# A change to a kernel

A Trainium2 kernel in raw Bass. Each change is traced through the code before it is run; then its result is given, and at the end why.

## The inputs

From the reference program:

~~~python
D_MODEL = 1024
BATCH = 1
SEQ = 512
DEPTH = 1
MEM_LEN = 256
EPS = 1e-6
POOL_WINDOWS = (2, 4, 8, 16)
POOL_GROUPS = len(POOL_WINDOWS)
POOL_GROUP_DIM = D_MODEL // 8
POOL_WIDTH = POOL_GROUPS * POOL_GROUP_DIM
MAX_WINDOW = max(POOL_WINDOWS)
SWA_HEAD_DIM = 64
SWA_HEADS = D_MODEL // SWA_HEAD_DIM
SWA_KV_HEADS = 2
SWA_GROUP = SWA_HEADS // SWA_KV_HEADS
SWA_WIDTH = SWA_HEADS * SWA_HEAD_DIM
SWA_KV_WIDTH = SWA_KV_HEADS * SWA_HEAD_DIM
WINDOW = 128
BLOCK = 128
ROPE_THETA = 10000.0
MEM_HEADS = 4
MEM_HEAD_DIM = D_MODEL // 8
MEM_WIDTH = MEM_HEADS * MEM_HEAD_DIM
N_BRANCHES = 3
IN_WIDTH = POOL_WIDTH + SWA_WIDTH + 2 * SWA_KV_WIDTH + MEM_WIDTH + N_BRANCHES * D_MODEL
PEER_HEADS = 8
N_KEYS = 128
N_EXPERTS = N_KEYS * N_KEYS
PEER_KEY_DIM = 256
PEER_HALF = PEER_KEY_DIM // 2
PEER_TOPK = 16
PEER_CHUNK = 128
NEG_INF = -1e30
kernel_name = "hybrid_pool_swa_mem_peer_block"
_drawn_inputs = setup_inputs
def setup_inputs(seed: int = 0) -> dict:
    key = jax.random.key(seed)
    ks = jax.random.split(key, 24)
    L, D = DEPTH, D_MODEL
    nrm = jax.random.normal
    x = nrm(ks[0], (BATCH, SEQ, D), jnp.float32)
    mem = nrm(ks[1], (BATCH, MEM_LEN, D), jnp.float32)
    positions = (jnp.arange(SEQ, dtype=jnp.int32)[None, :]
                 + jax.random.randint(ks[2], (BATCH, 1), 0, 1024, dtype=jnp.int32))
    return {
        "x": x,
        "mem": mem,
        "positions": positions,
        "norm1_g": 1.0 + 0.05 * nrm(ks[3], (L, D), jnp.float32),
        "mem_norm_g": 1.0 + 0.05 * nrm(ks[4], (L, D), jnp.float32),
        "w_in": nrm(ks[5], (L, D, IN_WIDTH), jnp.float32) * D ** -0.5,
        "w_pool": nrm(ks[6], (L, POOL_GROUPS, POOL_GROUP_DIM, POOL_GROUP_DIM), jnp.float32) * POOL_GROUP_DIM ** -0.5,
        "pool_scale": 1.0 + 0.1 * nrm(ks[7], (L, POOL_WIDTH), jnp.float32),
        "attn_sinks": 0.5 * nrm(ks[8], (L, SWA_HEADS), jnp.float32),
        "w_mem_kv": nrm(ks[9], (L, D, 2 * MEM_WIDTH), jnp.float32) * D ** -0.5,
        "w_branch_pool": nrm(ks[10], (L, POOL_WIDTH, D), jnp.float32) * POOL_WIDTH ** -0.5,
        "w_branch_swa": nrm(ks[11], (L, SWA_WIDTH, D), jnp.float32) * SWA_WIDTH ** -0.5,
        "w_branch_mem": nrm(ks[12], (L, MEM_WIDTH, D), jnp.float32) * MEM_WIDTH ** -0.5,
        "w_out": nrm(ks[13], (L, D, D), jnp.float32) * D ** -0.5,
        "norm2_g": 1.0 + 0.05 * nrm(ks[14], (L, D), jnp.float32),
        "peer_w_q": nrm(ks[15], (L, D, PEER_HEADS * PEER_KEY_DIM), jnp.float32) * D ** -0.5,
        "peer_sub_keys": nrm(ks[16], (L, PEER_HEADS, 2, N_KEYS, PEER_HALF), jnp.float32) * PEER_HALF ** -0.5,
        "peer_u": nrm(ks[17], (L, N_EXPERTS, D), jnp.float32) * D ** -0.5,
        "peer_v": nrm(ks[18], (L, N_EXPERTS, D), jnp.float32) * 0.5,
        "final_norm_g": 1.0 + 0.05 * nrm(ks[19], (D,), jnp.float32),
    }
def setup_inputs(seed=0):
    import zlib
    import numpy as np
    out = dict(_drawn_inputs(seed))
    spreads = {}
    factors = {'mem_norm_g': 3.722, 'attn_sinks': 8.0}
    for name, (base, spread) in spreads.items():
        noise = np.random.default_rng([zlib.crc32(name.encode()), seed]).standard_normal(out[name].shape)
        drawn = base * np.exp(spread * noise) if base else spread * noise
        out[name] = __import__('jax').numpy.asarray(drawn.astype(out[name].dtype))
    for name, factor in factors.items():
        out[name] = (out[name] * factor).astype(out[name].dtype)
    return out
~~~

## The kernel

This version passes the check below. Parts that the changes do not touch are left out, as marked.

~~~python
import math
from contextlib import ExitStack
import concourse.bass as bass
import numpy as np
from concourse import mybir
T, D, P = 512, 1024, 128
TT, KC = T // P, D // P
M = 256
MT = M // P
TD = T - P
DENSE = slice(P, T)
HEAD, WINDOW = 64, 128
POOL_WINDOWS = (2, 4, 8, 16)
PAD = max(POOL_WINDOWS)
# ... lines 15 to 17 left out
NI = NEXP // P
# ... lines 19 to 21 left out
S_K, S_V, S_VM = 0, 1, 10
S_POOL, S_KM = (2, 3, 5, 7), (4, 6, 8, 9)
POOL_BANK, KM_BANK, VM_BANK = (0, 1, 0, 1), (2, 3, 2, 0), (3, 4)
K_BANK, V_BANK, ROW_BANK = 4, 5, 7
X_PIECES = ((0, 1), (1, 2), (2, 4), (4, 6), (6, 8))
S_Q, S_QM, S_GATE = 14, 22, 26
GATE_CHUNKS = 5
GATE_BANKS, BRANCH_BANKS = (0, 2, 3), (1, 5, 4)
S_OUT = S_GATE + GATE_CHUNKS * KC
S_PQ = S_OUT + KC
S_U = S_PQ + 2 * PEER_H
S_EV = S_U + NI
# ... lines 34 to 40 stand in the diff
I_TAIL = NI - I_PLAIN - I_GATES
TOK_I = TD // I_GATES
STAGE_T = 48
BLOCKS = TD // STAGE_T
PER = STAGE_T // TOK_I
GROUP = 8
SMALLS = 3
QUARTERED = 28
# ... lines 49 to 71 left out
def build(nc, dram, out):
# ... lines 73 to 75 left out
    with ExitStack() as ctx:
# ... lines 77 to 80 left out
        class Place:
            def __init__(self, at):
                self.at = at
            def __call__(self, name, shape, dt=f32):
                size = int(np.prod(shape)) * (2 if dt == f16 else 4)
                line = 512 if size % 512 == 0 else 64
                at = (arena_at + self.at + line - 1) // line * line
# ... lines 88 to 93 left out
        hT_hi = keep("hT_hi", [KC, T], f32r)
        hT_lo = keep("hT_lo", [KC, T], f32r)
        raw = keep("raw", [RAW, D])
        w_hi = keep("w_hi", [2, D], f32r)
        w_lo = keep("w_lo", [2, D], f32r)
# ... lines 99 to 101 left out
        xrow = until("xrow", [T])
# ... lines 103 to 106 left out
        gains = keep("gains", [3, KC])
        pscale = keep("pscale", [4])
        sinks = keep("sinks", [16])
        freq = keep("freq", [2])
# ... lines 111 to 129 left out
        mem_sb = s("mem_sb", [MT, D])
        memT = s("memT", [KC, M])
        memT_hi = s("memT_hi", [KC, M], f32r)
        memT_lo = s("memT_lo", [KC, M], f32r)
        xT = s("xT", [KC, T])
        squares = s("squares", [D])
# ... lines 136 to 141 stand in the diff
        sinT = a("sinT", [T])
        mask = a("mask", [2, 2 * WINDOW])
        kdup = a("kdup", [2, WINDOW + T])
        v_sb = a("v_sb", [2, TT, HEAD])
        kmT = a("kmT", [4, M])
        vm = a("vm", [MT, T])
        pos_i = Place(a.at)("pos_i", [T], i32)
        vT = Place(a.at + 4 * T)("vT", [T])
        qr = a("qr", [2, T])
        swp = a("swp", [T])
        k_rot = Place(a.at)("k_rot", [T])
# ... lines 153 to 161 left out
        ub = p("ub", [PAD + T])
        sA = p("sA", [PAD + T])
        sB = p("sB", [PAD + T])
        rcnt = p("rcnt", [4, PAD])
# ... lines 166 to 213 left out
        bank = [both01[:, 0:512], both01[:, 512:1024]]
# ... lines 215 to 217 left out
        def sem(name):
            return ctx.enter_context(nc.semaphore(name))
        raw_loaded = [sem(f"raw_loaded{i}") for i in range(RAW)]
        hi_ready, lo_ready, chunk_used = sem("hi_ready"), sem("lo_ready"), sem("chunk_used")
        value_lo_ready = sem("value_lo_ready")
        proj_read = sem("proj_read")
        mem_loaded, gains_loaded, small_loaded = sem("mem_loaded"), sem("gains_loaded"), sem("small_loaded")
        x_loaded = [sem(f"x_loaded{t}") for t in range(TT)]
        consts = sem("consts")
        pool_step, dve_step, act_step = sem("pool_step"), sem("dve_step"), sem("act_step")
        eps_set = sem("eps_set")
# ... lines 229 to 235 stand in the diff
        memT_hi_ready = sem("memT_hi_ready")
        row_spread, row_turned, row_read = sem("row_spread"), sem("row_turned"), sem("row_read")
        scales_ready, gate_scaled, tables_ready = sem("scales_ready"), sem("gate_scaled"), sem("tables_ready")
        turned = sem("turned")
        turned_hi, turned_lo = sem("turned_hi"), sem("turned_lo")
        vm_read = sem("vm_read")
        angles, sines = sem("angles"), sem("sines")
        swapped, rotated = sem("swapped"), sem("rotated")
        k_ready, v_ready, v_turned = sem("k_ready"), sem("v_ready"), sem("v_turned")
        pooled, mixed = sem("pooled"), sem("mixed")
# ... lines 246 to 278 left out
        def _(sp):
            stream = dram["stream"]
            a_rows = dram["a"]
            g_rows = dram["g"]
            def load(n, slot, fresh=False, value=None):
                if value is not None:
                    sp.wait_ge(value_lo_ready, value)
                elif not fresh:
                    sp.wait_ge(lo_ready, n - RAW + 1)
                sp.dma_start(raw[:, slot, :], stream[bass.ds(n, 1), :, :].rearrange("n p c -> p (n c)")
                             ).then_inc(raw_loaded[slot], 16)
            def load_x(t):
                sp.dma_start(x_sb[:, t, :], dram["x"][t * P:(t + 1) * P, :]).then_inc(x_loaded[t], 16)
            for i, (k0, k1) in enumerate(X_PIECES):
# ... lines 293 to 318 stand in the diff
            sp.dma_start(gain2[:, :], dram["gain2"].broadcast_to([P, D])).then_inc(gain2_loaded, 16)
            sp.wait_ge(gate_scaled, 3 * KC)
            sp.dma_start(subkeys[:, :, :], dram["subkeys"]).then_inc(subkeys_loaded, 16)
            with sp.Fori(S_OUT // RAW * RAW + 2 * RAW, first_u - RAW + 1, RAW) as n0:
                for k in range(RAW):
                    load(n0 + k, k)
            def store_g(block, half, piece):
                q = NI // GROUP // 4
                rows = slice(piece * q * GROUP, (piece + 1) * q * GROUP)
# ... lines 328 to 334 left out
            def gate_block(b0, half, first=False):
                for k in range(PER):
                    at = I_PLAIN + half * PER + k
                    load(b0 * PER + (first_u + at), (first_u + at) % RAW)
                    if not first:
                        if k == 0:
                            sp.wait_ge(gate_read, b0 * (2 * PER) + (half * 2 * PER + 2))
# ... lines 342 to 348 left out
            def reload_a(j0, dj, fresh=False):
                slot = dj % 4
                if not fresh:
                    sp.wait_ge(weighted, j0 * 2 + (2 * dj - 6))
# ... lines 353 to 355 left out
            def reload_g(group, slot, done=None):
                if done is not None:
                    sp.wait_ge(weighted, done)
# ... lines 359 to 361 left out
            for k in range(I_TAIL):
                at = I_PLAIN + I_GATES + k
                early = first_u + at - RAW + 1 - S_EV
                load(first_u + at, (first_u + at) % RAW, value=early if early > 0 else None)
                if k == 0:
                    sp.wait_ge(gate_read, BLOCKS * 2 * PER + 2)
                if k < 4:
                    store_g(BLOCKS - 1, 1, k)
                if k == I_TAIL - 12:
                    for half in range(2):
                        sp.wait_ge(g_stored[half], 16 * 4 * BLOCKS // 2)
                    reload_g(0, 0)
                    for j in range(2):
                        sp.wait_ge(a_stored[j], 32)
                if k >= I_TAIL - 10 and k % 2 == 0 and k < I_TAIL - 2:
                    reload_a(0, (k - I_TAIL + 10) // 2, fresh=True)
            for parity in range(2):
                sp.wait_ge(a_stored[parity], 16 * NI // 4)
            sp.dma_start(gfin[:, :], dram["gfin"].broadcast_to([P, D])).then_inc(gfin_loaded, 16)
# ... lines 381 to 403 left out
            for t in range(TT):
                sp.wait_ge(final_ready, t + 1)
                sp.dma_start(out[t * P:(t + 1) * P, :], x_sb[:, t, :]).then_inc(out_stored, 16)
            sp.wait_ge(out_stored, 16 * TT)
        @block.gpsimd
        def _(pool):
            step = Steps(pool, pool_step)
            step(pool.memset(ident[:, :], 0.0))
            pool.affine_select(out=ident[:, :], in_=ident[:, :], compare_op=ALU.not_equal, fill=1.0,
                               base=0, pattern=[[-1, P]], channel_multiplier=1).then_inc(consts, 1)
# ... lines 414 to 425 left out
            pool.iota(rcnt[:, :, :], pattern=[[0, 4], [1, PAD]], base=1, channel_multiplier=0,
                      allow_small_or_imprecise_dtypes=True).then_inc(consts, 1)
            def low(n, k, pieces=1):
                pool.wait_ge(hi_ready, n + 1)
                for at in range(0, D, D // pieces):
                    cols = slice(at, at + D // pieces)
# ... lines 432 to 438 stand in the diff
                for k in range(RAW):
                    low(n0 + k, k)
            for n in range(S_U // RAW * RAW, S_U):
                low(n, n)
            table = dram["stream"].rearrange("n p c -> (n p) c")
# ... lines 444 to 459 left out
        def _(pe):
            passes = ((w_hi, 0), (w_hi, 1), (w_lo, 0))
            def chunk(n):
                pe.wait_ge(lo_ready, n + 1)
            def product(dst, slot, rhs, k0=0, k1=KC, r0=0, used=True, before=None):
# ... lines 465 to 470 left out
                if used:
                    last.then_inc(chunk_used, 1)
                return last
            def dense_product(dst, n, slot):
                pe.wait_ge(hi_ready, n + 1)
# ... lines 476 to 479 left out
                pe.wait_ge(lo_ready, n + 1)
# ... lines 481 to 483 left out
                last.then_inc(chunk_used, 1)
            hT = (hT_hi, hT_lo)
            mem_parts = (memT_hi, memT_lo)
            yT = (yT_hi, yT_lo)
            def project(n, rn, rhs, cols=T, strict=False, before=None):
                chunk(n)
                if strict:
                    pe.wait_ge(proj_read, rn)
                elif rn >= 2:
                    pe.wait_ge(proj_read, rn - 1)
                product(bank[0 if strict else rn % 2][:, 0:cols], n % 2, rhs, before=before)
            def split_ready(k):
                pe.wait_ge(turned_lo, k + 1)
# ... lines 497 to 520 stand in the diff
                if h == 0:
                    pe.wait_ge(memT_ready, KC)
                front_project(S_KM[h], bank[KM_BANK[h]][:, 0:M], mem_parts,
                              free=0 if h < 2 else (R_KM[0] if h == 2 else R_POOL[2]) + 1)
# ... lines 525 to 531 stand in the diff
                    for k in range(2):
                        for m in range(MT):
                            last = pe.matmul(bank[VM_BANK[m]][:, :], mem_parts[low_m][:, 2 * q + k, m * P:(m + 1) * P],
                                             w[:, q % 2, k * T:(k + 1) * T],
                                             start=(q == 0 and k == 0 and low_m == 0 and w is w_hi),
                                             stop=(q == 3 and k == 1 and w is w_lo))
                last.then_inc(chunk_used, 1)
            def turn_rows(first, count):
                pe.wait_ge(row_spread, first + count)
                if first > 0:
                    pe.wait_ge(row_read, 1)
                for t in range(count):
                    last = pe.transpose(bank[ROW_BANK][:, t * P:(t + 1) * P], wide_rstd[:, first + t, :], ident[:, :])
                last.then_inc(row_turned, 1)
            def turn_values():
                pe.wait_ge(proj_read, R_V + 1)
                for t in range(TT):
                    last = pe.transpose(bank[V_BANK][:, t * P:(t + 1) * P], vT[:, t * P:(t + 1) * P], ident[:, :])
                last.then_inc(v_turned, 1)
            def mix(gi):
                pe.wait_ge(pooled, gi + 1)
                if gi >= 2:
# ... lines 554 to 563 stand in the diff
            memory_keys(0)
            mix(0)
            pool_inputs(2)
            turn_rows(TT, MT)
            memory_keys(1)
            pe.wait_ge(row_read, 2)
            mix(1)
            pool_inputs(3)
            mix(2)
            memory_keys(2)
# ... lines 574 to 584 stand in the diff
                    pe.wait_ge(proj_read, rn)
                    if swaps is not None:
                        pe.wait_ge(swapped, swaps)
                for k in range(k0, k1):
                    for wi, (w, low) in enumerate(passes):
                        last = pe.matmul(bank[0][:, :], w[:, n % 2, k * P:(k + 1) * P], hT[low][:, k, :],
                                         start=(k == 0 and wi == 0), stop=(k == KC - 1 and wi == 2))
                if k1 == KC:
                    last.then_inc(chunk_used, 1)
# ... lines 594 to 790 left out
            def experts(i0, di):
                n, rn = S_U + di, R_U + di
                pe.wait_ge(proj_read, rn - 1 + i0)
# ... lines 794 to 806 left out
            with pe.Fori(0, I_GATES - 2 + 1, 2) as i0:
                for di in range(2):
                    experts(i0 + I_PLAIN, di)
                    for b in range(2):
# ... lines 811 to 813 left out
                        for tk in range(TOK_I // 2):
                            at = b * (TOK_I // 2) + tk
# ... lines 816 to 828 left out
            def weigh(i0, di, first=False):
                n, slot = S_EV + di, di % 2
                assert S_EV % 2 == 0
                pe.wait_ge(hi_ready, n + i0 + 1)
                pe.wait_ge(weighted_hi, i0 + (di + 1))
                for t in range(1, TT):
                    if first and t == TT - 1:
                        pe.wait_ge(proj_read, R_U + NI)
# ... lines 837 to 843 left out
                last.then_inc(chunk_used, 1)
            def weigh_tile(i, t, ready=False):
                if not ready:
                    pe.wait_ge(hi_ready, S_EV + i + 1)
# ... lines 848 to 862 left out
            weigh_tile(NI - 1, 1).then_inc(summed, 1)
            weigh_tile(NI - 1, 2, ready=True).then_inc(summed, 1)
            weigh_tile(NI - 2, 3, ready=True).then_inc(chunk_used, 1)
            weigh_tile(NI - 1, 3, ready=True).then_inc(chunk_used, 1)
        @block.scalar
# ... lines 868 to 876 stand in the diff
                if base >= 2:
                    act.wait_ge(chunk_used, loop + (base - 1))
                act.activation(w_hi[:, base % 2, :], raw[:, slot, :], ACT.Copy).then_inc(hi_ready, 1)
            act.wait_ge(eps_set, 1)
            step(act.activation(std[:, 7:8], eps[:, :], ACT.Sqrt))
            def input_high(k):
                piece = next(i for i, (k0, k1) in enumerate(X_PIECES) if k0 <= k < k1)
                act.wait_ge(xT_loaded[piece], 16)
                act.activation(hT_hi[:, k, :], xT[:, k, :], ACT.Copy,
                               scale=gains[:, 0, k:k + 1]).then_inc(xT_hi_ready, 1)
            def deviation(dst, src, t, col):
                step(act.activation(dst, src[:, t, :], ACT.Square, accum_out=ssum[:, col:col + 1]))
                act.activation(std[:, col:col + 1], ssum[:, col:col + 1], ACT.Sqrt, scale=1.0 / D,
                               bias=eps[:, :]).then_inc(std_ready, 1)
# ... lines 891 to 911 stand in the diff
                step(act.activation(squares[:, :], mem_sb[:, m, :], ACT.Square, accum_out=ssum[:, m:m + 1]))
            act.activation(std[:, 0:MT], ssum[:, 0:MT], ACT.Sqrt, scale=1.0 / D,
                           bias=eps[:, :]).then_inc(std_ready, 1)
            def turn_high(gain, base, k):
# ... lines 916 to 924 stand in the diff
                    act.wait_ge(rotated, j)
                b = K_BANK if j == 0 else rn % 2 if j < 3 else 0
                for qd in range(4):
                    last = act.activation(swp[32 * qd:32 * qd + 32, :],
# ... lines 929 to 935 stand in the diff
                    for h in range(2):
                        last = act.activation(kdup[h * HEAD:(h + 1) * HEAD, kv, WINDOW:],
                                              k_rot[kv * HEAD:(kv + 1) * HEAD, :], ACT.Copy)
                last.then_inc(k_ready, 1)
            def place_values():
                act.wait_ge(v_turned, 1)
                vb = bank[V_BANK][:, :].rearrange("p (t c) -> p t c", t=TT)
                for kv in range(2):
                    last = act.activation(v_sb[:, kv, :, :], vb[:, :, kv * HEAD:(kv + 1) * HEAD], ACT.Copy)
                last.then_inc(v_ready, 1)
            def mix_high(gi):
                act.wait_ge(mixed, gi + 1)
                act.activation(yT_hi[:, gi, :], bank[6 + gi % 2][:, :], ACT.Copy,
                               scale=pscale[:, gi:gi + 1]).then_inc(y_hi, 1)
            def memory_values_out():
                act.wait_ge(row_spread, TT + MT)
                act.wait_ge(chunk_used, S_VM + 4)
# ... lines 953 to 977 stand in the diff
                else:
                    act.wait_ge(chunk_used, S_Q + n + 2)
                    act.activation(qr[:, (n + 1) % 2, :], bank[0][:, :], ACT.Copy).then_inc(proj_read, 1)
            def turn_probs(count, made, first_n=0):
                for n in range(first_n, count):
# ... lines 983 to 985 left out
                    act.activation(probT[:, n % 2, :].rearrange(blocks, h=2, f=2)[:, :, first:, :],
                                   bank[6 + n % 2][:, :].rearrange(blocks, h=2, f=2)[:, :, first:, :],
                                   ACT.Copy).then_inc(probT_read, 1)
            def outputs_high(row, made):
                act.wait_ge(attended, made)
                act.activation(yT_hi[:, row, :], bank[1][:, :], ACT.Copy).then_inc(y_hi, 1)
# ... lines 992 to 1027 left out
            for c in range(KC):
# ... lines 1029 to 1038 left out
                act.activation(mg_hi[:, c:c + 1, :], part[:, 0:1, :], ACT.Copy).then_inc(merged_hi, 1)
# ... lines 1040 to 1051 left out
            with act.Fori(0, 2 * PEER_H - 4 + 1, 4) as c0:
                for dc in range(4):
                    base = S_PQ + dc
                    act.wait_ge(chunk_used, base + 1 + c0)
                    split(base + 2, loop=c0)
                    act.activation(qs[:, dc % 2, :], bank[(R_PQ + dc) % 2][:, :], ACT.Copy).then_inc(proj_read, 1)
            def gelu(i0, di, j0):
                base = S_U + di
                split(base + 2, loop=i0)
                act.wait_ge(chunk_used, base + 1 + i0)
# ... lines 1062 to 1066 left out
                if di % 2:
                    at = di % 4 // 2
# ... lines 1069 to 1098 left out
            def weigh_high(i0, di):
                act.wait_ge(weighted, i0 + (di + 1))
                act.activation(wT_hi[:, di % 2, :], wf[:, di % 2, :], ACT.Copy).then_inc(weighted_hi, 1)
# ... lines 1102 to 1132 left out
        def _(dve):
# ... lines 1134 to 1139 left out
            def normalise(dst, src, t, col):
                dve.tensor_scalar(dst[:, t, :], src[:, t, :], rstd[:, col:col + 1], None, ALU.mult).then_inc(normed, 1)
# ... lines 1142 to 1148 left out
            def turn_low(gain, base, k):
                dve.wait_ge(turned_hi, base + k + 1)
                dve.scalar_tensor_tensor(out=hT_lo[:, k, :], in0=bank[k][:, :],
                                         scalar=gains[:, gain, k:k + 1], in1=hT_hi[:, k, :].bitcast(f32),
                                         op0=ALU.mult, op1=ALU.subtract).then_inc(turned_lo, 1)
            def whole_turns(quarter):
                step(dve.tensor_scalar(turns, ang, 1.0 / two_pi, quarter, ALU.mult, ALU.add))
                step(dve.tensor_scalar(turns, turns, magic, None, ALU.add))
                step(dve.tensor_scalar(turns, turns, -magic, None, ALU.add))
            def take_turns(dst):
                step(dve.scalar_tensor_tensor(out=posf, in0=turns, scalar=-c1, in1=ang, op0=ALU.mult, op1=ALU.add))
                step(dve.scalar_tensor_tensor(out=dst[:, :], in0=turns, scalar=-c2, in1=posf, op0=ALU.mult, op1=ALU.add))
                step(dve.scalar_tensor_tensor(out=posf, in0=turns, scalar=-c3, in1=dst[:, :], op0=ALU.mult, op1=ALU.add))
            def clamp_angle(dst, quarter, made):
                step(dve.tensor_scalar(turns, posf, quarter * two_pi, limit, ALU.add, ALU.min))
                dve.tensor_scalar(dst[:, :], turns, -limit, None, ALU.max).then_inc(angles, 1)
                dve.wait_ge(angles, made)
            def input_low(k):
                dve.wait_ge(xT_hi_ready, k + 1)
                dve.scalar_tensor_tensor(out=hT_lo[:, k, :], in0=xT[:, k, :], scalar=gains[:, 0, k:k + 1],
                                         in1=hT_hi[:, k, :].bitcast(f32), op0=ALU.mult,
                                         op1=ALU.subtract).then_inc(xT_lo_ready, 1)
# ... lines 1171 to 1173 left out
            def input_rstd(t):
                dve.wait_ge(std_ready, t + 1)
                step(dve.reciprocal(rstd[:, 2 + t:3 + t], std[:, 2 + t:3 + t]))
                spread_rstd(2 + t, t)
            def memory_rstd():
                dve.wait_ge(std_ready, TT + 1)
# ... lines 1180 to 1188 stand in the diff
                                         op1=ALU.subtract).then_inc(memT_ready, 1)
            for k in range(KC):
                input_low(k)
            dve.wait_ge(consts, 2)
            for gi, w in enumerate(POOL_WINDOWS):
                last = dve.tensor_scalar(rcnt[:, gi, :], rcnt[:, gi, :], float(w), None, ALU.min)
# ... lines 1195 to 1220 stand in the diff
            dve.wait_ge(small_loaded, 16 * SMALLS)
            def rotate_bank(j, rn, dst):
                dve.wait_ge(swapped, j + 1)
                b = K_BANK if j == 0 else rn % 2 if j < 3 else 0
                dve.tensor_tensor(dst, bank[b][:, :], cosT[:, :], ALU.mult).then_inc(proj_read, 1)
            def rotate(j, rn, dst, bank_done=False):
                if not bank_done:
                    rotate_bank(j, rn, dst)
                step(dve.tensor_tensor(swp[:, :], swp[:, :], sinT[:, :], ALU.mult))
                dve.tensor_tensor(dst, dst, swp[:, :], ALU.add).then_inc(rotated, 1)
            def scale_tables():
                dve.wait_ge(sines, 2)
                for table in (cosT, sinT):
                    dve.tensor_tensor(table[:, :], table[:, :], xrow[:, :], ALU.mult).then_inc(tables_ready, 1)
                dve.wait_ge(tables_ready, 2)
            def memory_keys_out(h):
                dve.wait_ge(chunk_used, S_KM[h] + 1)
                dve.tensor_tensor(kmT[:, h, :], bank[KM_BANK[h]][:, 0:M], mrow[:, :], ALU.mult).then_inc(proj_read, 1)
            def window(gi):
                dve.wait_ge(chunk_used, S_POOL[gi] + 1)
                if gi >= 1:
# ... lines 1242 to 1261 stand in the diff
                                         scalar=pscale[:, gi:gi + 1], in1=yT_hi[:, gi, :].bitcast(f32),
# ... lines 1263 to 1285 stand in the diff
                                  ALU.subtract).then_inc(y_lo, 1)
            for u in range(8):
                pr = prob[u % 2]
                turned_q = (2 + u, R_Q + u + 1, qr[:, (u + 1) % 2, :])
                if u >= 2:
                    dve.wait_ge(probT_done, 4 * (u - 1))
# ... lines 1292 to 1307 left out
                dve.tensor_tensor(sdiff[:, :].rearrange("p (n h) -> p n h", h=2), snk,
                                  mcap[:, :].rearrange("p (n h) -> p n h", h=2), ALU.subtract).then_inc(capped, 1)
                if u < 7:
                    dve.wait_ge(proj_read, R_Q + u + 2)
                    rotate(*turned_q, bank_done=True)
                for j in range(2):
                    cols = slice(4 * j, 4 * j + 4)
# ... lines 1315 to 1343 left out
            with dve.Fori(0, KC) as c:
                step.value, step.made = c * per_turn + first_step, 0
                for q, b in enumerate(GATE_BANKS):
                    dve.wait_ge(chunk_used, c * GATE_CHUNKS + (S_GATE + q + 1))
                    dve.tensor_tensor(sg[:, q, :], bank[b][:, :], xrow[:, :], ALU.mult).then_inc(gate_scaled, 1)
                dve.wait_ge(gated, c * 3 + 6)
                dve.wait_ge(chunk_used, c * GATE_CHUNKS + (S_GATE + GATE_CHUNKS))
# ... lines 1351 to 1354 left out
                dve.tensor_tensor(part[:, 0, :], part[:, 0, :], part[:, 1, :], ALU.add).then_inc(merged, 1)
                dve.wait_ge(merged_hi, c + 1)
                dve.tensor_tensor(mg_lo[:, bass.ds(c, 1), :], part[:, 0:1, :],
                                  mg_hi[:, bass.ds(c, 1), :].bitcast(f32), ALU.subtract).then_inc(merged_lo, 1)
# ... lines 1359 to 1361 left out
            def add_input(t):
                if t < TT - 1:
                    dve.wait_ge(summed, t + 1)
                else:
                    dve.wait_ge(chunk_used, S_PQ)
                for half in range(2):
                    cols = slice(half * 512, (half + 1) * 512)
# ... lines 1369 to 1586 left out
            def final_sum(t):
# ... lines 1588 to 1595 left out
                for half in range(2):
                    cols = slice(half * 512, (half + 1) * 512)
# ... lines 1598 to 1627 left out
def layout(inputs):
# ... lines 1629 to 1636 left out
    def cols(w, idx):
# ... lines 1638 to 1641 left out
    for gi in range(4):
# ... lines 1643 to 1659 left out
    stream = np.concatenate([np.stack(chunks), u, f("peer_v")[0].reshape(NI, P, D),
                             f("peer_u")[0].reshape(NI, P, D)], axis=0)
    assert stream.shape == (CHUNKS + NI, P, D)
    half = HEAD // 2
    inv = (10000.0 ** (-np.arange(half, dtype=np.float64) / half)).astype(np.float32)
    sign = np.where(np.arange(P) % HEAD < half, -1.0, 1.0).astype(np.float32)
    freq = np.stack([inv[np.arange(P) % half], sign], axis=1)
    gains = np.stack([f(n)[0].reshape(KC, P).T for n in ("norm1_g", "mem_norm_g", "norm2_g")], axis=1)
# ... lines 1668 to 1679 left out
def kernel(**inputs):
# ... lines 1681 to 1683 left out
    arrays, dram = {}, {}
    for name, a in layout(inputs).items():
        arrays[name] = np.ascontiguousarray(a)
        dram[name] = nc.dram_tensor(name, arrays[name].shape, mybir.dt.from_np(arrays[name].dtype),
                                    kind="ExternalInput").ap()
    for name, shape in (("a", (NI // 2, P, 2 * TD)),
                        ("g", (NI // GROUP, P, BLOCKS, GROUP * STAGE_T))):
        dram[name] = nc.dram_tensor(name + "_rows", shape, mybir.dt.float32, kind="Internal").ap()
# ... lines 1692 to 1695 left out
~~~

## The check

Each version is built for the chip and then run in the instruction-level simulator with its race detector on. The run must end, and the outputs must be finite and agree with the reference within bounds. A version can fail by a data race, a semaphore race, a deadlock, NaN or inf, wrong values, a read of memory that it has not written, or a refusal by the build. The simulator fills memory that was never written with NaN and refuses most reads of bytes that still belong to an earlier tile.

## Change 1, to the kernel above

~~~diff
--- before.py
+++ after.py
@@ -34,7 +34,7 @@
 CHUNKS = S_EV + NI
 RAW = 4
 Q_ORDER = [q // 2 + 4 * (q % 2) for q in range(8)]
-R_V, R_POOL, R_K, R_KM = 0, (1, 3, 5, 7), 2, (4, 6, 8, 9)
+R_V, R_POOL, R_K, R_KM = 0, (1, 2, 4, 7), 6, (3, 5, 8, 9)
 R_Q, R_QM, R_PQ, R_U = 10, 18, 22, 38
 I_PLAIN, I_GATES = 60, 48
 I_SPREAD = 2
@@ -136,6 +136,7 @@
         ones = s("ones", [P])
         wide_rstd = s("wide_rstd", [TT + MT, P])
         mrow = s("mrow", [M])
+        few = s("few", [PAD])
         assert s.at <= y.at
         a = Place(y.at)
         cosT = a("cosT", [T])
@@ -229,7 +230,7 @@
         std_ready = sem("std_ready")
         normed = sem("normed")
         xT_loaded = [sem(f"xT_loaded{i}") for i in range(len(X_PIECES))]
-        first_loaded, first_hi = sem("first_loaded"), sem("first_hi")
+        half_loaded, half_hi = [sem("half_loaded0"), sem("half_loaded1")], sem("half_hi")
         angle_loaded, memT_loaded, subkeys_loaded = sem("angle_loaded"), sem("memT_loaded"), sem("subkeys_loaded")
         ones_set = sem("ones_set")
         xT_hi_ready, xT_lo_ready, memT_ready = sem("xT_hi_ready"), sem("xT_lo_ready"), sem("memT_ready")
@@ -293,26 +294,28 @@
                 sp.dma_start(xT[:, k0:k1, :], dram["xT"][:, k0:k1, :]).then_inc(xT_loaded[i], 16)
                 if i == 0:
                     sp.dma_start(gains[:, :, :], dram["gains"]).then_inc(gains_loaded, 16)
-            load(1, 1, fresh=True)
+            load_x(0)
+            load_x(1)
+            load(2, 2, fresh=True)
+            load_x(2)
+            load_x(3)
+            load(3, 3, fresh=True)
             sp.dma_start(freq[:, :], dram["freq"]).then_inc(angle_loaded, 16)
             sp.dma_start(pos_i[:, :], dram["positions"].broadcast_to([P, T])).then_inc(angle_loaded, 16)
-            load(2, 2, fresh=True)
-            load_x(0)
-            load_x(1)
-            load(3, 3, fresh=True)
-            load_x(2)
-            load_x(3)
             sp.dma_start(memT[:, :, :], dram["memT"]).then_inc(memT_loaded, 16)
-            for m in range(MT):
-                sp.dma_start(mem_sb[:, m, :], dram["mem"][m * P:(m + 1) * P, :]).then_inc(mem_loaded, 16)
             smalls = [(pscale[:, :], dram["pscale"]), (wpool[:, :, :], dram["wpool"]),
                       (sinks[:, :], dram["sinks"].broadcast_to([P, 16]))]
             assert len(smalls) == SMALLS
             for dst, src in smalls:
                 sp.dma_start(dst, src).then_inc(small_loaded, 16)
+            load(RAW, 0)
+            for m in range(MT):
+                sp.dma_start(mem_sb[:, m, :], dram["mem"][m * P:(m + 1) * P, :]).then_inc(mem_loaded, 16)
+            for n in range(RAW + 1, 2 * RAW):
+                load(n, n % RAW)
             first_u = S_U + AHEAD
             assert first_u % RAW == 0
-            with sp.Fori(RAW, S_OUT // RAW * RAW + RAW + 1, RAW) as n0:
+            with sp.Fori(2 * RAW, S_OUT // RAW * RAW + RAW + 1, RAW) as n0:
                 for k in range(RAW):
                     load(n0 + k, k)
             sp.wait_ge(chunk_used, S_OUT)
@@ -432,7 +435,23 @@
                     last = pool.tensor_tensor(w_lo[:, k % 2, cols], raw[:, k % RAW, cols],
                                               w_hi[:, k % 2, cols].bitcast(f32), ALU.subtract)
                 last.then_inc(lo_ready, 1)
-            with pool.Fori(0, QUARTERED - RAW + 1, RAW) as n0:
+            def low_half(n, half):
+                if half == 0:
+                    pool.wait_ge(half_hi, n + 1)
+                else:
+                    pool.wait_ge(hi_ready, n + 1)
+                for at in range(half * D // 2, (half + 1) * D // 2, D // 4):
+                    cols = slice(at, at + D // 4)
+                    last = pool.tensor_tensor(w_lo[:, n, cols], raw[:, n, cols], w_hi[:, n, cols].bitcast(f32),
+                                              ALU.subtract)
+                if half == 1:
+                    last.then_inc(lo_ready, 1)
+            for half in range(2):
+                for n in range(2):
+                    low_half(n, half)
+            for n in range(2, RAW):
+                low(n, n, pieces=4)
+            with pool.Fori(RAW, QUARTERED - RAW + 1, RAW) as n0:
                 for k in range(RAW):
                     low(n0 + k, k, pieces=4)
             with pool.Fori(QUARTERED, S_U // RAW * RAW - RAW + 1, RAW) as n0:
@@ -497,24 +516,34 @@
             def front_project(n, dst, rhs, free=0):
                 if free:
                     pe.wait_ge(proj_read, free)
-                if n > 0:
-                    pe.wait_ge(hi_ready, n + 1)
+                pe.wait_ge(hi_ready, n + 1)
                 for k in range(KC):
-                    if n == 0:
-                        if k == 0:
-                            pe.wait_ge(first_hi, 1)
-                        if k == KC // 2:
-                            pe.wait_ge(hi_ready, 1)
-                        pe.wait_ge(xT_hi_ready, k + 1)
                     pe.matmul(dst, w_hi[:, n % 2, k * P:(k + 1) * P], rhs[0][:, k, :], start=(k == 0), stop=False)
-                    if n == 0:
-                        pe.wait_ge(xT_lo_ready, k + 1)
                     pe.matmul(dst, w_hi[:, n % 2, k * P:(k + 1) * P], rhs[1][:, k, :], start=False, stop=False)
                 pe.wait_ge(lo_ready, n + 1)
                 for k in range(KC):
                     last = pe.matmul(dst, w_lo[:, n % 2, k * P:(k + 1) * P], rhs[0][:, k, :],
                                      start=False, stop=(k == KC - 1))
                 last.then_inc(chunk_used, 1)
+            def keys_and_values():
+                both_out = ((S_K, bank[K_BANK][:, :]), (S_V, bank[V_BANK][:, :]))
+                for k in range(KC):
+                    pe.wait_ge(xT_hi_ready, k + 1)
+                    for n, dst in both_out:
+                        if k == 0:
+                            pe.wait_ge(half_hi, n + 1)
+                        if k == KC // 2:
+                            pe.wait_ge(hi_ready, n + 1)
+                        pe.matmul(dst, w_hi[:, n, k * P:(k + 1) * P], hT_hi[:, k, :], start=(k == 0), stop=False)
+                    pe.wait_ge(xT_lo_ready, k + 1)
+                    for n, dst in both_out:
+                        pe.matmul(dst, w_hi[:, n, k * P:(k + 1) * P], hT_lo[:, k, :], start=False, stop=False)
+                for n, dst in both_out:
+                    pe.wait_ge(lo_ready, n + 1)
+                    for k in range(KC):
+                        last = pe.matmul(dst, w_lo[:, n, k * P:(k + 1) * P], hT_hi[:, k, :],
+                                         start=False, stop=(k == KC - 1))
+                    last.then_inc(chunk_used, 1)
             def pool_inputs(gi):
                 front_project(S_POOL[gi], bank[POOL_BANK[gi]][:, :], hT, free=0 if gi < 2 else R_POOL[gi - 2] + 1)
             def memory_keys(h):
@@ -525,7 +554,7 @@
             def memory_value_part(q):
                 pe.wait_ge(hi_ready, S_VM + q + 1)
                 if q == 0:
-                    pe.wait_ge(proj_read, R_KM[1] + 1)
+                    pe.wait_ge(proj_read, max(R_KM[1], R_K) + 1)
                 for low_m, w in ((0, w_hi), (1, w_hi), (0, w_lo)):
                     if w is w_lo:
                         pe.wait_ge(lo_ready, S_VM + q + 1)
@@ -554,10 +583,9 @@
                     pe.wait_ge(y_lo, gi - 1)
                 pe.matmul(bank[6 + gi % 2][:, :], wpool[:, gi, :], ub[:, PAD:], start=True,
                           stop=True).then_inc(mixed, 1)
-            front_project(S_K, bank[K_BANK][:, :], hT)
-            front_project(S_V, bank[V_BANK][:, :], hT)
+            pe.wait_ge(consts, 1)
+            keys_and_values()
             pool_inputs(0)
-            pe.wait_ge(consts, 1)
             turn_rows(0, TT)
             pool_inputs(1)
             turn_values()
@@ -574,11 +602,11 @@
             memory_keys(3)
             memory_value_part(0)
             memory_value_part(1)
-            mix(3)
             memory_value_part(2)
             memory_value_part(3)
             front_project(S_Q, bank[0][:, :], hT, free=R_Q)
-            project(S_Q + 1, R_Q + 1, hT)
+            mix(3)
+            front_project(S_Q + 1, bank[1][:, :], hT)
             def query_part(n, rn, swaps, k0, k1):
                 if k0 == 0:
                     chunk(n)
@@ -868,9 +896,10 @@
         def _(act):
             step = Steps(act, act_step)
             half_chunk = slice(0, D // 2), slice(D // 2, D)
-            for half, landed in enumerate((first_loaded, raw_loaded[0])):
-                act.dma_start(raw[:, 0, half_chunk[half]], dram["stream"][0, :, half_chunk[half]]
-                              ).then_inc(landed, 16)
+            for half in range(2):
+                for n in range(2):
+                    act.dma_start(raw[:, n, half_chunk[half]], dram["stream"][n, :, half_chunk[half]]
+                                  ).then_inc((raw_loaded if half else half_loaded)[n], 16)
             def split(base, loop=0):
                 slot = base % RAW
                 act.wait_ge(raw_loaded[slot], loop * (16 // RAW) + (base // RAW + 1) * 16)
@@ -891,21 +920,34 @@
             def x_deviation(t):
                 act.wait_ge(x_loaded[t], 16)
                 deviation(squares[:, :], x_sb, t, 2 + t)
-            act.wait_ge(first_loaded, 16)
-            act.activation(w_hi[:, 0, half_chunk[0]], raw[:, 0, half_chunk[0]], ACT.Copy).then_inc(first_hi, 1)
+            def half_split(n, half):
+                if half == 0:
+                    act.wait_ge(half_loaded[n], 16)
+                else:
+                    act.wait_ge(raw_loaded[n], 16)
+                act.activation(w_hi[:, n, half_chunk[half]], raw[:, n, half_chunk[half]], ACT.Copy
+                               ).then_inc(hi_ready if half else half_hi, 1)
+            half_split(0, 0)
             act.wait_ge(gains_loaded, 16)
             input_high(0)
-            input_high(1)
-            act.wait_ge(raw_loaded[0], 16)
-            act.activation(w_hi[:, 0, half_chunk[1]], raw[:, 0, half_chunk[1]], ACT.Copy).then_inc(hi_ready, 1)
-            for k in range(2, KC):
+            half_split(1, 0)
+            for k in range(1, 4):
                 input_high(k)
-            split(1)
-            split(2)
+            half_split(0, 1)
+            half_split(1, 1)
+            for k in range(4, KC):
+                input_high(k)
             for t in range(TT):
                 x_deviation(t)
                 if t == 2:
-                    split(3)
+                    split(2)
+            split(3)
+            act.wait_ge(memT_loaded, 16)
+            for k in range(KC):
+                act.activation(memT_hi[:, k, :], memT[:, k, :], ACT.Copy,
+                               scale=gains[:, 1, k:k + 1]).then_inc(memT_hi_ready, 1)
+            act.wait_ge(row_turned, 1)
+            act.activation(xrow[:, :], bank[ROW_BANK][:, :], ACT.Copy).then_inc(row_read, 1)
             split(4)
             act.wait_ge(mem_loaded, 16 * MT)
             for m in range(MT):
@@ -916,9 +958,6 @@
                 act.wait_ge(turned, base + k + 1)
                 act.activation(hT_hi[:, k, :], bank[k][:, :], ACT.Copy,
                                scale=gains[:, gain, k:k + 1]).then_inc(turned_hi, 1)
-            act.wait_ge(angles, 2)
-            act.activation(cosT[:, :], cosT[:, :], ACT.Sin).then_inc(sines, 1)
-            act.activation(sinT[:, :], sinT[:, :], ACT.Sin, scale=freq[:, 1:2]).then_inc(sines, 1)
             def swap(j, rn, n):
                 act.wait_ge(chunk_used, n + 1)
                 if j >= 1:
@@ -929,7 +968,6 @@
                                           bank[b][32 * (qd ^ 1):32 * (qd ^ 1) + 32, :], ACT.Copy)
                 last.then_inc(swapped, 1)
             split(5)
-            swap(0, R_K, S_K)
             def double_keys():
                 act.wait_ge(rotated, 1)
                 for kv in range(2):
@@ -953,25 +991,31 @@
                 for m in range(MT):
                     last = act.activation(vm[:, m, :], bank[VM_BANK[m]][:, :], ACT.Copy, scale=rstd[:, m:m + 1])
                 last.then_inc(vm_read, 1)
+            place_values()
             split(6)
-            place_values()
             mix_high(0)
-            double_keys()
+            act.wait_ge(row_turned, 2)
+            act.activation(mrow[:, :], bank[ROW_BANK][:, 0:M], ACT.Copy).then_inc(row_read, 1)
+            swap(0, R_K, S_K)
             split(7)
+            act.wait_ge(angles, 2)
+            act.activation(cosT[:, :], cosT[:, :], ACT.Sin).then_inc(sines, 1)
+            act.activation(sinT[:, :], sinT[:, :], ACT.Sin, scale=freq[:, 1:2]).then_inc(sines, 1)
+            mix_high(1)
             split(8)
-            mix_high(1)
             split(9)
             mix_high(2)
             split(10)
             split(11)
+            double_keys()
             split(12)
             split(13)
-            mix_high(3)
             split(14)
             split(15)
             memory_values_out()
             split(S_Q + 2)
             swap(1, R_Q, S_Q)
+            mix_high(3)
             def next_q(n):
                 if n + 1 < 8:
                     swap(2 + n, R_Q + n + 1, S_Q + n + 1)
@@ -1180,9 +1224,7 @@
                 step(dve.reciprocal(rstd[:, 0:MT], std[:, 0:MT]))
                 for m in range(MT):
                     spread_rstd(m, TT + m)
-            def memory_split(k):
-                dve.tensor_scalar(memT_hi[:, k, :], memT[:, k, :], gains[:, 1, k:k + 1], None,
-                                  ALU.mult).then_inc(memT_hi_ready, 1)
+            def memory_low(k):
                 dve.wait_ge(memT_hi_ready, k + 1)
                 dve.scalar_tensor_tensor(out=memT_lo[:, k, :], in0=memT[:, k, :], scalar=gains[:, 1, k:k + 1],
                                          in1=memT_hi[:, k, :].bitcast(f32), op0=ALU.mult,
@@ -1195,26 +1237,18 @@
             step(last)
             step(dve.reciprocal(rcnt[:, :, :], rcnt[:, :, :]))
             dve.wait_ge(angle_loaded, 32)
+            input_rstd(0)
+            input_rstd(1)
             step(dve.tensor_copy(posf, pos_i[:, :]))
             step(dve.tensor_scalar(ang, posf, freq[:, 0:1], None, ALU.mult))
+            input_rstd(2)
             whole_turns(0.0)
-            take_turns(sinT)
-            input_rstd(0)
-            clamp_angle(sinT, 0.0, 1)
-            whole_turns(0.25)
-            input_rstd(1)
-            take_turns(cosT)
-            clamp_angle(cosT, 0.25, 2)
-            input_rstd(2)
             input_rstd(3)
             dve.wait_ge(row_spread, TT)
             dve.tensor_scalar(prs[:, :], rstd[:, 2:2 + TT], P ** -0.5, None, ALU.mult).then_inc(scales_ready, 1)
             dve.tensor_scalar(nrs[:, :], rstd[:, 2:2 + TT], -(P ** -0.5), None, ALU.mult).then_inc(scales_ready, 1)
-            dve.wait_ge(memT_loaded, 16)
             for k in range(KC):
-                memory_split(k)
-            dve.wait_ge(row_turned, 1)
-            dve.tensor_copy(xrow[:, :], bank[ROW_BANK][:, :]).then_inc(row_read, 1)
+                memory_low(k)
             dve.wait_ge(row_read, 1)
             dve.wait_ge(chunk_used, S_V + 1)
             dve.tensor_tensor(vT[:, :], bank[V_BANK][:, :], xrow[:, :], ALU.mult).then_inc(proj_read, 1)
@@ -1242,20 +1276,18 @@
                     dve.wait_ge(pooled, gi)
                 dve.tensor_tensor(sA[:, PAD:], bank[POOL_BANK[gi]][:, :], xrow[:, :], ALU.mult).then_inc(proj_read, 1)
                 dve.wait_ge(proj_read, R_POOL[gi] + 1)
-                if gi >= 1:
-                    dve.wait_ge(mixed, gi)
-                step(dve.tensor_scalar(ub[:, PAD:], sA[:, PAD:], -1.0, None, ALU.mult))
-                src, dst = sA, sB
-                for lv in range(gi + 1):
+                bufs = {0: (sA, sB), 1: (sA, sB, ub), 2: (sA, sB, ub, sB), 3: (sA, sB, ub, sB, ub)}[gi]
+                for lv, (src, dst) in enumerate(zip(bufs, bufs[1:])):
                     sh = 1 << lv
+                    if lv == 1:
+                        dve.wait_ge(mixed, gi)
                     step(dve.tensor_tensor(dst[:, PAD:], src[:, PAD:], src[:, PAD - sh:PAD + T - sh], ALU.add))
-                    src, dst = dst, src
-                w = POOL_WINDOWS[gi]
-                step(dve.tensor_tensor(dst[:, PAD:2 * PAD], src[:, PAD:2 * PAD], rcnt[:, gi, :], ALU.mult))
-                step(dve.scalar_tensor_tensor(out=ub[:, 2 * PAD:], in0=src[:, 2 * PAD:], scalar=1.0 / w,
-                                              in1=ub[:, 2 * PAD:], op0=ALU.mult, op1=ALU.add))
-                dve.tensor_tensor(ub[:, PAD:2 * PAD], dst[:, PAD:2 * PAD], ub[:, PAD:2 * PAD],
-                                  ALU.add).then_inc(pooled, 1)
+                src, w = bufs[-1], POOL_WINDOWS[gi]
+                step(dve.tensor_tensor(few[:, :], src[:, PAD:2 * PAD], rcnt[:, gi, :], ALU.mult))
+                dve.scalar_tensor_tensor(out=ub[:, 2 * PAD:], in0=src[:, 2 * PAD:], scalar=1.0 / w,
+                                         in1=sA[:, 2 * PAD:], op0=ALU.mult, op1=ALU.subtract)
+                dve.tensor_tensor(ub[:, PAD:2 * PAD], few[:, :], sA[:, PAD:2 * PAD],
+                                  ALU.subtract).then_inc(pooled, 1)
             def mix_low(gi):
                 dve.wait_ge(y_hi, gi + 1)
                 dve.scalar_tensor_tensor(out=yT_lo[:, gi, :], in0=bank[6 + gi % 2][:, :],
@@ -1263,23 +1295,26 @@
                                          op0=ALU.mult, op1=ALU.subtract).then_inc(y_lo, 1)
             window(0)
             memory_rstd()
-            scale_tables()
-            rotate(0, R_K, k_rot[:, :])
+            take_turns(sinT)
             window(1)
+            clamp_angle(sinT, 0.0, 1)
             mix_low(0)
-            dve.wait_ge(row_turned, 2)
-            dve.tensor_copy(mrow[:, :], bank[ROW_BANK][:, 0:M]).then_inc(row_read, 1)
             dve.wait_ge(row_read, 2)
             memory_keys_out(0)
+            whole_turns(0.25)
+            take_turns(cosT)
+            clamp_angle(cosT, 0.25, 2)
             window(2)
             memory_keys_out(1)
             mix_low(1)
+            scale_tables()
+            rotate(0, R_K, k_rot[:, :])
             window(3)
             memory_keys_out(2)
             mix_low(2)
             memory_keys_out(3)
+            rotate(1, R_Q, qr[:, 0, :])
             mix_low(3)
-            rotate(1, R_Q, qr[:, 0, :])
             def outputs_low(row, made):
                 dve.wait_ge(y_hi, made)
                 dve.tensor_tensor(yT_lo[:, row, :], bank[1][:, :], yT_hi[:, row, :].bitcast(f32),
~~~

### Trace

1. Hunks in order.
 - Constants: read counts move, to R_POOL (1,2,4,7), R_K 6, R_KM (3,5,8,9).
 - `few`: 64 bytes a partition at the end of `s`.
 - Semaphores: `first_*` become `half_loaded[2]` and `half_hi`.
 - SP: x loads earlier, chunk 1 no longer loaded here, chunks 4 to 7 peeled, loop from 8.
 - Pool: `low_half` for chunks 0 and 1, chunks 2 and 3 peeled, loop from 4.
 - PE: `keys_and_values` fills banks 4 and 5 together; `memory_value_part` waits on R_K too; mix(3) moves behind S_Q; S_Q+1 uses `front_project`.
 - ACT: four half DMAs; half splits; memT_hi, xrow and mrow written here; Sin, swap(0), double_keys and mix_high(3) later.
 - DVE: memT_hi gone, angle work spread out, `window` rewritten over sA, sB, ub, `few`; rotations moved.

2. Do the read counts match DVE order? All early `proj_read` increments are on DVE: vT →1, window(0) →2, window(1) →3, keys_out(0) →4, window(2) →5, keys_out(1) →6, rotate(0) →7, window(3) →8, keys_out(2) →9, keys_out(3) →10. The constants name exactly these positions, and R_Q stays 10.

3. Bank reuse on PE.
 - pool_inputs(2), bank 0, waits 2; pool_inputs(3), bank 1, waits 3.
 - memory_keys(2), bank 2, waits 4; memory_keys(3), bank 0, waits 5, after window(2) read it.
 - Values into banks 3 and 4 wait `max(R_KM[1], R_K) + 1` = 7. Bank 4 is also read by ACT's swap(0), but rotate_bank waits `swapped` first, so 7 covers both readers.
 - S_Q waits 10. S_Q+1 writes bank 1 with no `free`, but window(3)'s read was count 8 and PE already waited for 10.

4. Raw slots. ACT's four DMAs give half_loaded[n] 16 and raw_loaded[n] 16 for n=0,1, one DMA per semaphore at that stage. load(4) waits lo_ready 1 and lifts raw_loaded[0] to 32; split(4) waits (4//4+1)*16 = 32. Chunk 5 waits lo_ready 2. SP loop n0=8 waits lo_ready 5, and its unchanged end leads into the following loop.

5. Half splitting. ACT order gives half_hi 1 for chunk 0 and 2 for chunk 1; hi_ready follows as 1, 2. Pool's low_half(n,0) waits half_hi n+1, low_half(n,1) waits hi_ready n+1 and increments lo_ready once per chunk, in order 0, 1. Its ranges are 0,256 and 512,768, covering D. Chunks 2 and 3 follow, then 4..27 (n0 last 24), then 28 on. Could `w_lo` slot 0 be overwritten early for chunk 2? hi_ready 3 needs split(2), which waits chunk_used 1, after PE's low pass of chunk 0. No.

6. `keys_and_values`: each bank starts at k=0 and stops at the last low product. Groups open together are in banks 4 and 5, so one group's start does not clear the other's bits; by the Trainium skill's PSUM page the clearing region is one bank. `half_hi n+1` at k=0 and `hi_ready n+1` at k=4 precede the columns used. hT_hi and hT_lo are each waited per k. Later front_project calls lost their xT waits, but PE has passed all eight by then.

7. Rows. ACT copies bank 7 to xrow after row_turned 1, row_read 1; DVE waits row_read 1. turn_rows(TT, MT) waits row_read 1 before rewriting bank 7; ACT writes mrow, row_read 2; DVE waits 2 before keys_out(0), PE waits 2 before mix(1) writes bank 7. memT_hi: ACT writes after memT_loaded, DVE's memory_low waits memT_hi_ready k+1, PE waits memT_ready 8.

8. Is there a wait cycle?
 - ACT's split(3) needs chunk_used 2, from keys_and_values, which needs only the halves, hT and Pool. xrow needs row_turned 1: pool_inputs(0) (chunk 2, already split) and row_spread 4, which DVE gives before memory_low.
 - split(4) needs chunk_used 3. place_values needs turn_values: vT at DVE, chunk 3 at PE. split(6) needs chunk_used 5, memory_keys(0).
 - mix_high(0) needs window(0). mrow needs pool_inputs(2), chunk 5, already split, and row_spread 6: memory_rstd, whose std_ready 5 comes before place_values.
 - angles 2 needs DVE through window(1), mix_low(0), keys_out(0); y_hi 1 and row_read 2 were already given by ACT.
 - DVE window(2) needs mixed 2: mix(1), after chunk 6. mix_low(1) needs mix_high(1), behind the sines. rotate(0) needs sines 2, swapped 1.
 - split(10) needs chunk_used 9, with proj_read 4. double_keys needs rotate(0), before window(3). split(12) needs proj_read 7.
 - S_Q needs 10. ACT swap(1) precedes mix_high(3) and DVE rotate(1) precedes mix_low(3), the same order on both.
 No cycle.

9. `window` arithmetic. gi=0: sB = two-sum of sA; ub = sB/2 − sA. gi=1: sA→sB→ub. gi=2: sA→sB→ub→sB. gi=3: sA→sB→ub→sB→ub with shifts 1,2,4,8. `few` takes the first 16 columns times rcnt, then minus sA. This equals mean minus input as before; the in-place ub result at gi=1 and 3 reads and writes the same element.

10. `window` ordering. First write of ub for gi≥1 is at lv 1, after `mixed` ≥ gi, so the preceding mix has read it. sA is rewritten only after `pooled` ≥ gi. The last long operation has no increment of its own; the next one on the same queue increments `pooled`. The Trainium skill states VectorE is strict FIFO, and the two write disjoint columns; the printed code uses the same last-increment form. `few` is written under `step` before its read.

11. Padding: at gi=2, lv=2 reads `ub[:, PAD-4:]`, and ub's first PAD columns are a new read. Who zeroes them? The pad writes of sA and sB are in left-out lines; ub is declared with the same `[PAD + T]` shape beside them, yet no printed line clears its pad. At gi=3 the ub-sourced level is again shift 4, so columns 12 to 15 of the pad matter. Undecided by print.

12. Angle temporaries: `turns`, `posf`, `ang` now live across window(0), window(1), keys_out(0) and ACT's swap(0). Their placement is left out. sinT and cosT themselves sit in `a` and have no intervening writer. pos_i is copied before qr[0] is written; vT is transposed before qr[1] is.

13. mix(3) late: bank 7 is read by mix_high(3) and mix_low(3) before DVE enters the attention loop, whose outputs the probability transposes into banks 6 and 7 need. The score banks are unseen. y_hi and y_lo counts keep order 1 to 4.

14. Space: `few` adds 64 bytes before `assert s.at <= y.at`; the total cannot be formed here.

15. Weighing: counts, banks, slots and cycles close. The riskiest new access is ub's pad in `src[:, PAD - sh:PAD + T - sh]`; its closing line is hidden, and the next risk is aliasing of `turns`, `posf` and `ang`. Among printed lines, `dve.wait_ge(mixed, gi)` closes the ub overwrite. No printed line shows a fault, so a pass is forecast, with reserve for an uncleared pad.

Verdict before the run: it passes the check (chance of passing: 71 in 100).

### Result

The version passed the check.

## Why change 1 passed

A near version failed with a semaphore race:

~~~text
SemaphoreRace: Activation (I-4969) waits for semaphore $128 half_loaded >= 16, which can be met by Activation (I-4961) (incremented it to 16) and also by Activation (I-4962) (incremented it to 32): on hardware the wait may pass after either.
~~~

From that version to this one:

~~~diff
--- before.py
+++ after.py
@@ -231,5 +231,5 @@
         normed = sem("normed")
         xT_loaded = [sem(f"xT_loaded{i}") for i in range(len(X_PIECES))]
-        half_loaded, half_hi = sem("half_loaded"), sem("half_hi")
+        half_loaded, half_hi = [sem("half_loaded0"), sem("half_loaded1")], sem("half_hi")
         angle_loaded, memT_loaded, subkeys_loaded = sem("angle_loaded"), sem("memT_loaded"), sem("subkeys_loaded")
         ones_set = sem("ones_set")
@@ -555,5 +555,5 @@
                 pe.wait_ge(hi_ready, S_VM + q + 1)
                 if q == 0:
-                    pe.wait_ge(proj_read, R_KM[1] + 1)
+                    pe.wait_ge(proj_read, max(R_KM[1], R_K) + 1)
                 for low_m, w in ((0, w_hi), (1, w_hi), (0, w_lo)):
                     if w is w_lo:
@@ -900,5 +900,5 @@
                 for n in range(2):
                     act.dma_start(raw[:, n, half_chunk[half]], dram["stream"][n, :, half_chunk[half]]
-                                  ).then_inc(raw_loaded[n] if half else half_loaded, 16)
+                                  ).then_inc((raw_loaded if half else half_loaded)[n], 16)
             def split(base, loop=0):
                 slot = base % RAW
@@ -923,5 +923,5 @@
             def half_split(n, half):
                 if half == 0:
-                    act.wait_ge(half_loaded, 16 * (n + 1))
+                    act.wait_ge(half_loaded[n], 16)
                 else:
                     act.wait_ge(raw_loaded[n], 16)
~~~

The easiest place to break is the loading of chunks 0 and 1 in halves. ACT issues four DMAs, and the two first halves are in flight together. `half_split(n, 0)` must read `raw[:, n, half_chunk[0]]` only after its own half has landed.

The line that keeps this right is `).then_inc((raw_loaded if half else half_loaded)[n], 16)`, paired with `act.wait_ge(half_loaded[n], 16)`. Each first half has its own semaphore, so 16 can come from one DMA only. At that point `raw_loaded[0]` and `raw_loaded[1]` also count one DMA each, and `load(RAW, 0)` waits for `lo_ready` 1 before it raises `raw_loaded[0]` to 32.

In the near version both first halves incremented one `half_loaded`, with waits of `16 * (n + 1)`. Its message names that pair: the wait for 16 could be met by I-4961 or by I-4962. The deciding rule is behind the message: where a wait counts a DMA in flight, an increment that the wait does not count must be ordered after the wait or after the increments that it counts, and the two first halves are not ordered with each other. The DMA skill page gives the chip side: two DMAs in flight that share one semaphore can fill its count before the first has landed.

The other differing line, `pe.wait_ge(proj_read, max(R_KM[1], R_K) + 1)`, concerns a separate hazard that the message does not report. The near version's wait of 6 did not cover `rotate(0)`'s read of bank 4, which is count 7; step 3 of the trace checked that wait.

Downstream, `half_hi` is incremented in the order chunk 0, chunk 1 on ACT alone, so Pool and PE can wait for `n + 1`. Behaviour on a chip is not run.

The trace in hindsight. The forecast was right. Step 4 decided it: "one DMA per semaphore at that stage" is the property that the near version lacked; step 5 followed the halves onward.

Step 6 is false in "Later front_project calls lost their xT waits": the removed waits stood under `if n == 0`, so only the chunk 0 call ever had them.

Step 11 rested on left-out lines. The pass settles, for the simulator, that the pad of `ub` is written and holds values that give right sums. It likewise settles step 12's placement of `turns`, `posf` and `ang`, step 13's unseen attention banks and step 14's space. Step 8's claim that DVE gives `row_spread` before `memory_low` also leaned on the unseen body of `spread_rstd`. Step 15 ranked the pad above the semaphores, the place where the near version failed.

To carry over. When a load is cut into several DMAs in flight together, check that each wait's count can be reached only once the DMAs whose bytes are read next have landed: give each DMA in flight its own semaphore, or wait for the total of all the DMAs in flight that share one, as `dve.wait_ge(angle_loaded, 32)` does.
